# A change to a kernel

A Trainium2 kernel in raw Bass. Each change is traced through the code before it is run; then its result is given, and at the end why.

## The inputs

From the reference program:

~~~python
D_MODEL = 1024
BATCH = 1
SEQ = 256
DEPTH = 2
HEAD_DIM = 64
NSA_HEADS = 6
NSA_KV_GROUPS = 2
NSA_REP = NSA_HEADS // NSA_KV_GROUPS
N_BRANCH = 3
CMP_LEN = 32
CMP_STRIDE = 16
CMP_HIDDEN = 2 * HEAD_DIM
SEL_BLOCK = 64
SEL_TOP_N = 16
WINDOW = 512
NSA_Q_BLOCK = 32
MLA_HEADS = 5
MLA_Q_RANK = 256
MLA_KV_RANK = 128
MLA_NOPE_DIM = 64
MLA_ROPE_DIM = 32
MLA_V_DIM = 64
ATTN_Q_BLOCK = 128
RET_HEADS = 5
RET_CHUNK = 128
ROPE_THETA = 500000.0
PARTIAL_ROPE_DIM = HEAD_DIM // 4
RET_THETA = 10000.0
D_FF = 4 * D_MODEL
NORM_EPS = 1e-6
NEG_INF = -1e30
FORCE_SCORE = 1e9
NSA_Q_W = NSA_HEADS * HEAD_DIM
NSA_KV_W = NSA_KV_GROUPS * HEAD_DIM
NSA_GATE_W = NSA_HEADS * N_BRANCH
MLA_OUT_W = MLA_HEADS * MLA_V_DIM
RET_W = RET_HEADS * HEAD_DIM
MIX_WIDTH = NSA_Q_W + MLA_OUT_W + RET_W
IN_SIZES = (NSA_Q_W, NSA_KV_W, NSA_KV_W, NSA_KV_W, NSA_KV_W, NSA_KV_W, NSA_KV_W, NSA_GATE_W,
            MLA_Q_RANK, MLA_KV_RANK, MLA_ROPE_DIM, RET_W, RET_W, RET_W, RET_W)
CONV_K = 3
def setup_inputs(seed=0):
    out = dict(first_inputs(seed))
    for name, value in second_inputs(seed + 1).items():
        if name != "x":
            out[name + "_2"] = value
    return out
def setup_inputs(seed=0):
    import zlib
    import numpy as np
    out = dict(_drawn_inputs(seed))
    spreads = {}
    factors = {'cmp_pos_k': 8.0,
     'mla_q_norm': 8.0,
     'mla_kv_norm': 8.0,
     'ret_gn_gain': 6.011,
     'pool_scale_2': 3.314,
     'q_norm_w_2': 8.0,
     'k_norm_w_2': 8.0}
    for name, (base, spread) in spreads.items():
        noise = np.random.default_rng([zlib.crc32(name.encode()), seed]).standard_normal(out[name].shape)
        drawn = base * np.exp(spread * noise) if base else spread * noise
        out[name] = __import__('jax').numpy.asarray(drawn.astype(out[name].dtype))
    for name, factor in factors.items():
        out[name] = (out[name] * factor).astype(out[name].dtype)
    return out
~~~

## The kernel

This version passes the check below. Parts that the changes do not touch are left out, as marked.

~~~python
import concourse.bass as bass
from concourse import mybir
from contextlib import ExitStack
import numpy as np
F32 = mybir.dt.float32
I32 = mybir.dt.int32
F32R = mybir.dt.float32r
ALU = mybir.AluOpType
ACT = mybir.ActivationFunctionType
AX = mybir.AxisListType
P = 128
D = 1024
# ... lines 13 to 15 left out
LAYERS = 2
# ... lines 17 to 24 left out
F1 = D_FF1 // P
ATTN_HEADS = 8
# ... lines 27 to 32 left out
TILE = 2048
RING = 4
UNIT = TILE // 2
SPLIT = 4
assert KC * 256 == TILE
UNITS1 = ["q0", "q1", "q2", "ks", "kw", "kc", "vc", "cq0", "cq1", "ckv", "kpe", "rqa", "rqb", "rka", "rkb", "r4"]
ROPED1 = ["q0", "q1", "q2", "ks", "kw", "kc", "kpe", "rqa", "rqb", "rka", "rkb", "r4"]
UNITS2 = [f"q{b}" for b in range(4)] + [f"k{b}" for b in range(4)]
LATER2 = ["pa", "pb", "cua", "cub", "cba", "cbb", "cca", "ccb"]
MIXERS = ["P", "C", "A"]
# ... lines 43 to 55 stand in the diff
    [(UNITS2[2 * i], UNITS2[2 * i + 1]) for i in range(4)]
    + [("v", j) for j in range(2)]
    + [(LATER2[2 * i], LATER2[2 * i + 1]) for i in range(4)]
    + [("gate", j) for j in range(GATES // 2)]
    + [("mix", j) for j in range(KC // 2)]
    + [("wout", j) for j in range(4)]
    + [("gu", j) for j in range(F2)]
    + [("down", j) for j in range(KC * F2 // 16)]
)
T1, T2 = len(TILES1), len(TILES2)
WHOLE = ("cmpk", "cmpv", "small", "ada")
def last_user(tiles, t, half):
    kind, j = tiles[t]
    n = 2 * j + half if isinstance(j, int) else None
    if kind in ("tm", "v"):
        return f"{kind}{j}{TT - 1}"
    if kind in ("cmpk", "cmpv"):
# ... lines 73 to 75 left out
    if kind in ("wout", "up", "gate", "mix"):
        return {"wout": "wo", "up": "up", "gate": "g", "mix": "A"}[kind] + str(n)
    if kind == "gu":
        return ("gt", "up")[half] + str(j)
    if kind == "down":
        k = F1 if tiles is TILES1 else F2
        m = 8 * n + 7
        return f"dn{m // k}" + (f".{m % k}" if m % k != k - 1 else "")
    return (kind, j)[half]
def split_units(tiles):
    return [(t, half, last_user(tiles, t, half)) for t, (kind, _) in enumerate(tiles) if kind not in WHOLE
            for half in range(2)]
SU1, SU2 = split_units(TILES1), split_units(TILES2)
NU1, NU2 = len(SU1), len(SU2)
HEADS1 = [("slc", h) for h in range(NSA_HEADS)] + [("win", h) for h in range(NSA_HEADS)] \
    + [("mla", h) for h in range(MLA_HEADS)]
NH1, NH2 = len(HEADS1), ATTN_HEADS
def down_steps(kf):
    out = []
    for n in range(KC):
        for k in range(kf):
            if (n * kf + k) % 8 == 7 and k < kf - 1:
# ... lines 98 to 110 stand in the diff
        1: ["hidv", "mq0"],
        2: ["mq1", "rot_mq0", "mk0", "mk1"],
        3: ["mq2", "rot_mq1", "mk2", "mk3"],
        4: ["mq3", "rot_mq2", "mk4", "mv0", "kcc"],
        5: ["mq4", "rot_mq3", "mv1", "vbd"],
        6: ["rot_mq4", "cs0", "cs1"],
        7: ["rs0"],
        8: ["rs1", "ro0"],
# ... lines 119 to 123 left out
    return steps.get(i, [])
def order1():
    out = ["ss1"]
    for i, u in enumerate(UNITS1):
        out.append(u)
        if i >= 1 and UNITS1[i - 1] in ROPED1:
            out.append("rot_" + UNITS1[i - 1])
    out += ["ssq", "ssk"]
    for j in range(4):
        for t in range(TT):
            out.append(f"tm{j}{t}")
            if (j, t) == (0, 0):
                out.append("rot_r4")
    for i in range(NH1 + 2):
        out += behind1(i)
    out += [f"mt{c}" for c in range(KC)] + [f"wo{n}" for n in range(KC)] + ["ss2"]
    out += [f"up{n}" for n in range(F1)]
    return out + down_steps(F1)
def gates_at(i):
    steps = NH2 + 2
    return range(GATES * i // steps, GATES * (i + 1) // steps)
def order2():
    out = ["ss1"]
    for b in range(len(UNITS2) + 3):
        if b < 8:
            out.append(UNITS2[b])
        if 1 <= b < 9:
            out.append("ss_" + UNITS2[b - 1])
        if b >= 3:
            out.append("rot_" + UNITS2[b - 3])
# ... lines 154 to 160 left out
    for n in range(F2):
        out += [f"gt{n}", f"up{n}"]
    return out + down_steps(F2)
BANKS = 4
class Turns:
# ... lines 166 to 174 left out
    def full(self, name, layer):
        return layer * self.total + (self.base + self.at[name] + 1)
    def free(self, name, layer):
        b = self.bank(name)
        return layer * self.uses[b] + (self.free_base[b] + self.turn[name] // BANKS)
    def drained(self, name, layer):
        return self.free(name, layer) + 1
# ... lines 182 to 193 left out
N_CONST = _place(CONSTS, [("ident", 128), ("rotp", 128), ("rotm", 128), ("rotr", 128), ("half", 128), ("ones", 128),
# ... lines 195 to 202 left out
def constants():
# ... lines 204 to 207 left out
    def rotation(starts, half):
        m = np.zeros((P, P), np.float32)
        for s in starts:
            for i in range(half):
                m[s + half + i, s + i] = -1.0
                m[s + i, s + half + i] = 1.0
# ... lines 214 to 219 left out
    put("half", (i[:, None] // HD == i[None, :] // HD).astype(np.float32))
# ... lines 221 to 248 left out
def trn_kernel(nc, consts, vec1, vec2, once, pos, xin, stream, out):
    ctx = ExitStack()
    with ctx:
# ... lines 252 to 264 left out
        ring = sb("ring", [P, RING, TILE])
        x = sb("x", [P, KC, S])
        wH = sb("wH", [P, SPLIT, UNIT], F32R)
        wL = sb("wL", [P, SPLIT, UNIT], F32R)
# ... lines 269 to 271 left out
        BIG = 24 * S
        WORK = F1 * S * 2 - BIG
        region_at = nc.sbuf_base
        region = sb("region", [P, F1 * S * 2])
        def rounded(name, at, k):
            return nc.alloc_sbuf_tensor_at(name, [P, k, S], F32R, offset=region_at + 4 * at)
        aH, aL = rounded("aH", 0, F1), rounded("aL", F1 * S, F1)
        big = region[:, 0:BIG].rearrange("p (c s) -> p c s", s=S)
# ... lines 280 to 289 left out
        sq_h = nc.alloc_sbuf_tensor_at("sq_h", [P, KC, S], F32, offset=h_at)
# ... lines 291 to 335 left out
        modall = sb("modall", [P, LAYERS, 48])
        mod = sb("mod", [P, 48])
        mods = sb("mods", [P, 3, KC])
        adac = sb("adac", [P, 48])
        cb2 = onc[:, KC:KC + D]
        sm = sb("sm", [P, 2, 384])
        pr = sb("pr", [P, 2, 384])
        prT = sb("prT", [P, 2, 384])
        latsq3 = pr[:, :, :].rearrange("p a b -> p (a b)").rearrange("p (c s) -> p c s", c=3)
        nmax = sb("nmax", [P, NH1, 2])
# ... lines 346 to 356 stand in the diff
        fk = [big[:, 16 + 2 * j:18 + 2 * j, :].rearrange("p a s -> p (a s)")[:, 0:480]
              .rearrange("p (m g n) -> p m g n", m=16, g=2) for j in range(2)]
        xk = [big[:, 20 + 2 * j:22 + 2 * j, :] for j in range(2)]
        cqn = big[:, 3:6, :]
        acc = [bank(f"acc{i}") for i in range(BANKS)]
        ps_s = [bank(f"ps_s{i}") for i in range(2)]
        ps_t = bank("ps_t")
        ps_o = bank("ps_o")
# ... lines 365 to 376 left out
        got = [sem(f"got{i}") for i in range(RING)]
# ... lines 378 to 423 left out
        nmax_ready, p_ready = sem("nmax_ready"), sem("p_ready")
# ... lines 425 to 427 left out
        ada_dve, ada_pool, ada_act = sem("ada_dve"), sem("ada_pool"), sem("ada_act")
# ... lines 429 to 469 left out
        VISITS2 = [LAYERS * len([u for u in range(T1) if u % RING == s_]) for s_ in range(RING)]
# ... lines 471 to 473 left out
        LO2 = LAYERS * NU1
        def ro_all(k):
            return big[:, 3 * k:3 * k + 3, :].rearrange("p a s -> p (a s)")[:, 0:640]
# ... lines 477 to 479 left out
            return ro_all(1).rearrange("p (t f) -> p t f", t=TT)
        block = ctx.enter_context(nc.Block())
        @block.sync
        def _(sp):
            sp.dma_start(x[:], xin).then_inc(x_in, 16)
            sp.dma_start(cst[:], consts).then_inc(inputs_in, 16)
            def load(slot, at):
# ... lines 487 to 493 stand in the diff
                    n = max(u for u, (tile_, _, _) in enumerate(units) if tile_ == t)
                    sp.wait_ge(lo_ready, layer * len(units) + (lo_base + n + 1))
            def rest(tiles, turns, units, lo_base, layer, first):
                for t in range(RING, len(tiles)):
                    wait_free(tiles, turns, units, lo_base, layer, t - RING)
                    load(t % RING, first + t)
            def ahead(tiles, turns, units, lo_base, layer, first):
                n = len(tiles)
                for t in range(n - RING, n):
                    wait_free(tiles, turns, units, lo_base, layer, t)
                    load(t % RING, first + n + t % RING)
            sp.dma_start(v2all[:], vec2).then_inc(inputs_in, 16)
            for s_ in range(RING):
                load(s_, s_)
            with sp.Fori(0, LAYERS) as layer:
                rest(TILES1, A1, SU1, 0, layer, layer * T1)
                ahead(TILES1, A1, SU1, 0, layer, layer * T1)
            with sp.Fori(0, LAYERS - 1) as layer:
                rest(TILES2, A2, SU2, LO2, layer, layer * T2 + LAYERS * T1)
                ahead(TILES2, A2, SU2, LO2, layer, layer * T2 + LAYERS * T1)
            rest(TILES2, A2, SU2, LO2, LAYERS - 1, (LAYERS - 1) * T2 + LAYERS * T1)
            for c in range(0, KC, 2):
                sp.wait_ge(x_ready, X_FINAL + c + 2)
                sp.dma_start(out[:, c:c + 2, :], x[:, c:c + 2, :]).then_inc(stored, 16)
            sp.wait_ge(stored, 16 * KC // 2)
        @block.tensor
        def _(pe):
# ... lines 521 to 524 left out
            def enter(turns, layer, tiles, visits_base, units, lo_base):
                state.update(turns=turns, layer=layer, next=0, tiles=tiles, visits=visits_base, units=units,
                             lo_base=lo_base, unit=0)
            def open_acc(name):
                tn = state["turns"]
                assert tn.turn[name] == state["next"], name
                state["next"] += 1
                pe.wait_ge(acc_drained[tn.bank(name)], tn.free(name, state["layer"]))
                return acc[tn.bank(name)]
            def tile(kind, j):
                t = state["tiles"].index((kind, j))
                slot = t % RING
                n = len([u for u in range(len(state["tiles"])) if u % RING == slot])
                pe.wait_ge(got[slot], state["layer"] * (16 * n) + 16 * (state["visits"][slot] + t // RING + 1))
                return ring[:, slot, :]
            def next_unit():
                u = state["unit"]
                state["unit"] += 1
                pe.wait_ge(lo_ready, state["layer"] * len(state["units"]) + (state["lo_base"] + u + 1))
                return wH[:, u % SPLIT, :], wL[:, u % SPLIT, :]
            def split_product(out, w, y, first, last):
                pe.matmul(out, w[0], y[0], start=first, stop=False)
# ... lines 547 to 550 left out
            def project(name, y, h_base=None):
                wh, wl = blocks(next_unit())
                a = open_acc(name)
                for c in range(KC):
                    if h_base is not None:
                        pe.wait_ge(h_ready, state["layer"] * (2 * KC) + (h_base + c + 1))
# ... lines 557 to 569 left out
            def down(kf, ready, base):
                wh = wl = None
                for n in range(KC):
                    a = open_acc(f"dn{n}")
                    for k in range(kf):
# ... lines 575 to 577 left out
                        if n == 0:
                            pe.wait_ge(ready, state["layer"] * kf + (base + k + 1))
# ... lines 580 to 584 left out
            def sum_squares(name, base):
                sq = sq_in if name == "ss2" else sq_h
# ... lines 587 to 595 left out
            def drained(name):
                tn = state["turns"]
                pe.wait_ge(acc_drained[tn.bank(name)], tn.drained(name, state["layer"]))
            def attention(head, n, base, filler):
                L = state["layer"]
# ... lines 601 to 628 left out
            with pe.Fori(0, LAYERS) as L:
                enter(A1, L, TILES1, [0] * RING, SU1, 0)
                sum_squares("ss1", L * 8)
                def rot1(u):
                    drained(u)
                    i = UNITS1.index(u)
# ... lines 635 to 655 left out
                def hidden(kind):
                    j = ("k", "v").index(kind)
# ... lines 658 to 757 left out
                attention(head1, NH1, 0, others)
# ... lines 759 to 769 left out
                for n in range(F1):
                    project(f"up{n}", hs, KC if n == 0 else None)
                down(F1, a_ready, 0)
            enter(AF, 0, TILES2, VISITS2, SU2, LO2)
            sum_squares("ssf", LAYERS * 8)
            with pe.Fori(0, LAYERS) as L:
                enter(A2, L, TILES2, VISITS2, SU2, LO2)
                sum_squares("ss1", L * 8 + Q2)
                for b in range(len(UNITS2) + 3):
                    if b < 8:
                        project(UNITS2[b], hs, H2 if b == 0 else None)
                    if 1 <= b < 9:
                        pe.wait_ge(raw2_sq, L * 8 + b)
                        a = open_acc("ss_" + UNITS2[b - 1])
                        pe.matmul(a[:, 0:S], C("half"), sq2[:, b - 1, :], start=True, stop=True).then_inc(acc_full, 1)
# ... lines 785 to 802 left out
                attention(head2, NH2, LAYERS * NH1, gates)
# ... lines 804 to 812 left out
                for n in range(KC):
                    wh, wl = blocks(next_unit())
                    for name, first, k in (("P", 0, 2), ("C", 2, 2), ("A", 4, 4)):
                        a = open_acc(f"{name}{n}")
                        for c in range(first, first + k):
                            yh, yl = (y1H, y1L) if c < 4 else (y2H, y2L)
                            last = split_product(a[:, 0:S], (wh[:, c, :], wl[:, c, :]), (yh[:, c % 4, :], yl[:, c % 4, :]),
                                                 c == first, c == first + k - 1)
# ... lines 821 to 825 left out
                for n in range(F2):
                    project(f"gt{n}", hs, H2 + KC if n == 0 else None)
                    project(f"up{n}", hs)
# ... lines 829 to 832 left out
        def _(act):
# ... lines 834 to 837 left out
            for i in range(4):
                act.activation(sq_h[:, 2 * i:2 * i + 2, :], x[:, 2 * i:2 * i + 2, :], ACT.Square).then_inc(sq_ready, 1)
# ... lines 840 to 843 left out
            act.activation(ada_t, cb2, ACT.Tanh, scale=0.5).then_inc(ctanh, 1)
# ... lines 845 to 855 left out
            def take(tn, name, L, dst, rows=slice(0, P), n=S, func=ACT.Copy, **kw):
# ... lines 857 to 860 left out
            def round_h(count):
                for c in range(KC):
                    act.wait_ge(h_pre, count + (c + 1))
                    act.activation(hH[:, c, :], tmp4[c % 4], ACT.Copy).then_inc(hh_ready, 1)
            def out_and_norm(first_unit, x_count, tn, L):
                for n in range(KC):
                    feed(first_unit + n + 1 + SPLIT)
                    if n % 2 == 1:
# ... lines 869 to 874 stand in the diff
            def feed(count):
                tn, L = fed["tn"], fed["L"]
                for u in range(fed["next"], min(count, len(fed["units"]))):
                    t, half, _ = fed["units"][u]
                    slot = t % RING
                    if half == 0:
                        n = len([v for v in range(len(fed["tiles"])) if v % RING == slot])
                        act.wait_ge(got[slot], L * (16 * n) + 16 * (fed["visits"][slot] + t // RING + 1))
                    if u >= SPLIT:
                        act.wait_ge(acc_full, tn.full(fed["units"][u - SPLIT][2], L))
# ... lines 885 to 890 stand in the diff
                act.activation(ny[:, i, :], ny[:, i, :], ACT.Exp, scale=-0.5).then_inc(y_ready, 1)
            def down_squares(steps, x_count):
                release = {name: u for u, (_, _, name) in enumerate(fed["units"]) if name.startswith("dn")}
                for name in steps:
                    if "." not in name and int(name[2:]) % 2 == 1:
                        n = int(name[2:])
                        act.wait_ge(x_ready, x_count + (n + 1))
                        square_pair(n // 2, sq_h)
                    if name in release:
                        feed(release[name] + 1 + SPLIT)
            def attention(n, base, L, extra):
                for i in range(n + 1):
                    if i < n:
                        act.wait_ge(nmax_ready, L * n + (base + i + 1))
                        act.activation(pr[:, i % 2, 0:P], sm[:, i % 2, 0:P], ACT.Exp,
                                       bias=nmax[:, i, 0:1], accum_out=psumv[:, i, 0:1])
                        act.activation(pr[:, i % 2, P:3 * P], sm[:, i % 2, P:3 * P], ACT.Exp,
                                       bias=nmax[:, i, 1:2], accum_out=psumv[:, i, 1:2]).then_inc(p_ready, 1)
                    if i >= 1:
                        act.wait_ge(pt_full, L * n + (base + i))
                        act.activation(prT[:, (i - 1) % 2, :], ps_t[:, 0:3 * P], ACT.Copy).then_inc(pt_copied, 1)
                    extra(i)
            with act.Fori(0, LAYERS) as L:
                act.wait_ge(vec_ready, L + 1)
                feed_layer(A1, TILES1, SU1, 0, [0] * RING, L)
# ... lines 916 to 919 left out
                for i, u in enumerate(UNITS1):
                    take(A1, u, L, raw[:, i, :])
                    if u in ("cq0", "cq1", "ckv"):
                        k = ("cq0", "cq1", "ckv").index(u)
                        act.wait_ge(acc_drained[A1.bank(u)], A1.drained(u, L))
                        act.activation(latsq3[:, k, :], raw[:, i, :], ACT.Square).then_inc(latsq, 1)
                    feed(i + 1 + SPLIT)
                estimate(A1, "ssq", L, 0)
                estimate(A1, "ssk", L, 1)
                for j in range(4):
                    for t in range(TT):
                        take(A1, f"tm{j}{t}", L, tokm[:, t, 256 * j:256 * j + TM_W[j]], n=TM_W[j])
                    feed(min(16 + 2 * (j + 1) + SPLIT, 24))
                act.wait_ge(acc_drained[A1.bank("tm11")], A1.drained("tm11", L))
# ... lines 934 to 942 stand in the diff
                        act.activation(gel[:, 1, 0:60], gel[:, 1, 0:60], ACT.Exp, scale=-2.0 * GELU_C).then_inc(ge, 1)
                    if i == 7:
                        act.wait_ge(csub, L + 1)
                        act.activation(pc[:], pc[:], ACT.Exp).then_inc(cexp, 1)
                    if i == 8:
                        act.activation(rgx_(), tokm[:, :, RG:RG + 320], ACT.Tanh, scale=0.5).then_inc(gexp, 1)
                    for name in behind1(i) + [n for n in behind1(i - 1) if n[:2] == "ro" and n[:3] != "rot"]:
# ... lines 950 to 960 left out
                        elif name[:2] == "ro" and name[:3] != "rot" and name in behind1(i - 1):
                            a = full(A1, name, L)
                            act.activation(ro_(n), a[:, 0:2 * HD].rearrange("p (t d) -> p t d", t=TT), ACT.Copy)\
# ... lines 964 to 968 left out
                    ada(i)
                attention(NH1, 0, L, behind)
                feed(24 + SPLIT // 2)
                for c in range(KC):
                    a = full(A1, f"mt{c}", L)
                    act.activation(hH[:, c, :], a[:, 0:S], ACT.Copy).then_inc(tH_ready, 1)
                feed(24 + SPLIT)
                out_and_norm(24, L * (2 * KC), A1, L)
                round_h(L * (2 * KC) + KC)
                for n in range(F1):
                    a = full(A1, f"up{n}", L)
                    if n >= 4:
                        act.wait_ge(a_ready, L * F1 + (n - 3))
                    act.activation(r4[n % 4], a[:, 0:S], ACT.Relu).then_inc(acc_drained[A1.bank(f"up{n}")], 1)
# ... lines 983 to 988 stand in the diff
            for i in range(4):
                act.wait_ge(x_ready, LAYERS * 2 * KC + 2 * i + 2)
                square_pair(i, sq_h)
            end_layer()
            with act.Fori(0, LAYERS) as L:
                act.wait_ge(vec_ready, L + (LAYERS + 1))
                feed_layer(A2, TILES2, SU2, LO2, VISITS2, L)
# ... lines 996 to 1021 left out
                for b in range(2):
                    act.wait_ge(ycf_ready, L * 2 + (b + 1))
                    act.activation(y1H[:, 2 + b, :], yc[:, b, :], ACT.Copy).then_inc(ycH_ready, 1)
                def gates(i):
                    for n in gates_at(i):
                        take(A2, f"g{n}", L, big[:, n, :], func=ACT.Tanh, scale=0.5)
                        feed(20 + n + 1 + SPLIT)
                attention(NH2, LAYERS * NH1, L, gates)
                gates(NH2 + 1)
                for c in range(4):
                    a = full(A2, f"yt{c}", L)
                    act.activation(y2H[:, c, :], a[:, 0:S], ACT.Copy).then_inc(tH_ready, 1)
                for n in range(KC):
                    feed(44 + n + 1 + SPLIT)
                    act.wait_ge(mg_ready, L * KC + (n + 1))
                    act.activation(hH[:, n, :], merged[:, n % 4, :], ACT.Copy).then_inc(mgH_ready, 1)
                out_and_norm(52, L * (2 * KC) + X2, A2, L)
                round_h(L * (2 * KC) + (H2 + KC))
                for n in range(F2):
# ... lines 1041 to 1046 left out
                    act.activation(aH[:, n, :], pair2[n % 2], ACT.Copy).then_inc(a2H_ready, 1)
# ... lines 1048 to 1051 left out
        def _(dve):
# ... lines 1053 to 1061 left out
            TTN, TSC, STT = nc.vector.tensor_tensor, nc.vector.tensor_scalar, nc.vector.scalar_tensor_tensor
            dve.wait_ge(inputs_in, 16 * 5)
            posf, ang, k, r = big[:, 0:2, :], big[:, 2:6, :], big[:, 6:10, :], big[:, 10:14, :]
# ... lines 1065 to 1077 left out
            link(STT(r, k, -c1, ang, ALU.mult, ALU.add))
            link(STT(r, k, -c2, r, ALU.mult, ALU.add))
            link(STT(r, k, -c3, r, ALU.mult, ALU.add))
            lim = 3.1415925
            TSC(trig[:, 1, :, :], r, lim, -lim, ALU.min, ALU.max).then_inc(trig_arg, 1)
            link(STT(k, r, -1.0, r, ALU.mult, ALU.max))
            TSC(trig[:, 0, :, :], k, -1.0, float(np.pi / 2), ALU.mult, ALU.add).then_inc(trig_arg, 1)
            dve.wait_ge(ctanh, 1)
            link(STT(cb2, ada_t, 1.0, cb2, ALU.add, ALU.mult))
            dve.wait_ge(trig_ready, 2)
            end_layer()
# ... lines 1089 to 1097 stand in the diff
                    dve.wait_ge(hi_ready, fed["L"] * len(fed["units"]) + (fed["lo_base"] + u + 1))
# ... lines 1099 to 1104 stand in the diff
                for c in range(KC + 1):
                    if c < KC:
                        last = STT(tmp4[c % 4], x[:, c, :], gain(c), rstd[:], ALU.mult, ALU.mult)
                        if shift is not None:
                            link(last)
                            last = TSC(tmp4[c % 4], tmp4[c % 4], shift(c), None, ALU.add)
                        last.then_inc(h_pre, 1)
                    if c >= 1:
                        dve.wait_ge(hh_ready, count + c)
                        rest_of(hL[:, c - 1, :], tmp4[(c - 1) % 4], hH[:, c - 1, :]).then_inc(h_ready, 1)
            def last_product(steps, units, turns, L, evac):
                release = {name: u for u, (_, _, name) in enumerate(units) if name.startswith("dn")}
                for name in steps:
# ... lines 1118 to 1124 left out
            def refine(i, count, v=None, y=None, t=None, dst=None):
# ... lines 1126 to 1129 left out
                link(TTN(t, y, y, ALU.mult))
                link(STT(t, v, -0.5, t, ALU.mult, ALU.mult))
                link(STT(dst, t, 1.5, y, ALU.add, ALU.mult))
            def rope(tn, name, L, src, tab, outs, signal, rows=slice(0, P)):
                turn_of_rope[0] ^= 1
                tc, ts = tcs[:, turn_of_rope[0], :], tss[:, turn_of_rope[0], :]
                TTN(tc[rows, :], src, trig[rows, 0, tab, :], ALU.mult)
                a = full(tn, "rot_" + name, L)
                TTN(ts[rows, :], a[rows, 0:S], trig[rows, 1, tab, :], ALU.mult)\
                    .then_inc(acc_drained[tn.bank("rot_" + name)], 1)
                dve.wait_ge(acc_drained[tn.bank("rot_" + name)], tn.drained("rot_" + name, L))
                for dst, part in outs:
                    last = TTN(dst, tc[part, :], ts[part, :], ALU.add)
                last.then_inc(signal, 1)
            def scores(i, n, base, L, scale):
                if i >= 2:
                    dve.wait_ge(p_ready, L * n + (base + i - 1))
                dve.wait_ge(s_full, L * n + (base + i + 1))
                STT(sm[:, i % 2, :], ps_s[i % 2][:, 0:384], scale, C("mask"), ALU.mult, ALU.add).then_inc(s_drained, 1)
                dve.wait_ge(s_drained, L * n + (base + i + 3))
                nc.vector.tensor_reduce(nmax[:, i, 0:1], sm[:, i % 2, 0:P], AX.X, ALU.max, negate=True)
                nc.vector.tensor_reduce(nmax[:, i, 1:2], sm[:, i % 2, P:3 * P], AX.X, ALU.max, negate=True)\
                    .then_inc(nmax_ready, 1)
            with dve.Fori(0, LAYERS) as L:
# ... lines 1154 to 1160 stand in the diff
                refine(0, None)
                norm_out(lambda c: V1("ln1", c), None, L * (2 * KC))
                feed(SPLIT)
                def rope1_block(u):
                    i = UNITS1.index(u)
                    dve.wait_ge(acc_drained[A1.bank(u)], A1.drained(u, L))
                    allr = slice(0, P)
                    if u == "kpe":
# ... lines 1169 to 1181 left out
                def shifted(src, j):
# ... lines 1183 to 1187 left out
                    for g in range(2):
# ... lines 1189 to 1192 left out
                        TTN(part[:, 0:8, :], a0, pos_[:, 0:8].unsqueeze(2).to_broadcast([P, 8, N_CMP]), ALU.add)
                        last = TTN(part[:, 8:16, :], a1, pos_[:, 8:16].unsqueeze(2).to_broadcast([P, 8, N_CMP]), ALU.add)
# ... lines 1195 to 1206 left out
                for c in range(2):
                    STT(cqn[:, c, :], raw[:, 7 + c, :], V1("qn", c), rstd[:], ALU.mult, ALU.mult).then_inc(lat_ready, 1)
                dve.wait_ge(y_ready, L * Y1 + 3)
                refine(1, None)
                STT(cqn[:, 2, :], raw[:, 9, :], V1("kvn", 0), rstd[:], ALU.mult, ALU.mult).then_inc(lat_ready, 1)
# ... lines 1212 to 1219 left out
                def output(i):
                    kind, hh = HEADS1[i]
                    dve.wait_ge(p_ready, L * NH1 + (i + 1))
                    link(nc.vector.reciprocal(coef[:, i, :], psumv[:, i, :]))
                    if kind != "mla":
                        b = 3 * hh + (1 if kind == "slc" else 2)
                        link(TTN(coef[:, i, :].unsqueeze(2), coef[:, i, :].unsqueeze(2), gate[:, :, b:b + 1], ALU.mult))
                    dve.wait_ge(o_full, L * NH1 + (i + 1))
                    for t in range(TT):
                        o = ps_o[:, 64 * t:64 * t + 64]
                        if kind != "win":
                            m = mixed[:, t, 384 + 64 * hh:448 + 64 * hh] if kind == "mla" else \
                                mixed[:, t, 64 * hh:64 * hh + 64]
                            last = TSC(m, o, coef[:, i, t:t + 1], None, ALU.mult)
                        else:
# ... lines 1235 to 1248 stand in the diff
                    if hh >= 2:
                        dve.wait_ge(acc_full, A1.full(f"ro{hh - 2}", L))
                    TTN(w[:, 0:S], a[:, 0:S], decay[:, hh, :], ALU.mult)
                    TTN(w[:, S:S + P], a[:, S:S + P], decay[:, hh, 0:P], ALU.mult).then_inc(rw_ready, 1)
                    dve.wait_ge(rw_ready, L * RET_HEADS + (hh + 1))
                    dve.sem_inc(acc_drained[A1.bank(f"rs{hh}")], 1)
                o10 = ro_all(0).rearrange("p (h d) -> p h d", d=HD)
                s10 = gn_squares.rearrange("p (h d) -> p h d", d=HD)
                gx_ = rgx_()
                bg = lambda v: v.unsqueeze(2).to_broadcast([P, 10, HD])
                def gelu_argument():
# ... lines 1260 to 1262 left out
                    link(TTN(gu, gx, gx, ALU.mult))
                    link(TSC(gu, gu, 0.044715, 1.0, ALU.mult, ALU.add))
                    TTN(gu, gu, gx, ALU.mult).then_inc(ge, 1)
                def gelu():
# ... lines 1267 to 1271 left out
                    for j in range(2):
                        last = TTN(hid[:, j, :].rearrange("p (g n) -> p g n", g=2)[:, :, 0:N_CMP],
# ... lines 1274 to 1291 left out
                def mask_values():
                    a = full(A1, "vbd", L)
                    TTN(vbd[0:96, :].rearrange("p (h d) -> p h d", h=NSA_HEADS),
# ... lines 1295 to 1300 left out
                def compressed_softmax():
                    split = lambda v: v.rearrange("p (t g n) -> p g t n", t=TT, g=2)
                    for g in range(2):
                        a = full(A1, f"cs{g}", L)
                        STT(split(pc)[:, g, :, :], a[:, 0:96].rearrange("p (t n) -> p t n", t=TT), HD ** -0.5,
# ... lines 1306 to 1308 left out
                    TTN(pc3, pc3, bc(cst12[:, 0, :]), ALU.subtract).then_inc(csub, 1)
                def compressed_weights():
                    dve.wait_ge(cexp, L + 1)
                    link(TTN(pc[:], pc[:], C("ckeep"), ALU.mult))
# ... lines 1313 to 1316 left out
                    link(TTN(cst12[:, 2, :].rearrange("p (t h) -> p t h", t=TT),
                             cst12[:, 2, :].rearrange("p (t h) -> p t h", t=TT), g4[:, :, :, 0], ALU.mult))
                    TTN(pc3, pc3, bc(cst12[:, 2, :]), ALU.mult).then_inc(pc_ready, 1)
                def add_compressed():
                    dve.wait_ge(o_drained, L * NH1 + 11)
                    for t in range(TT):
                        a = full(A1, f"co{t}", L)
                        TTN(mixed[:, t, 0:384], a[:, 0:384], mixed[:, t, 0:384], ALU.add)\
# ... lines 1325 to 1346 left out
                def group_norm(i):
# ... lines 1348 to 1351 left out
                    if i == 14:
                        link(TTN(o10, o10, bg(gnst[:, 1, :]), ALU.subtract))
                        link(TTN(s10, o10, o10, ALU.mult))
# ... lines 1355 to 1357 left out
                    if i == 12:
                        dve.wait_ge(gexp, L * 2 + 2)
                        link(STT(gx_, gx_, 1.0, tokm[:, :, RG:RG + 320], ALU.add, ALU.mult))
                    if i == 13:
                        link(TTN(gx_, gx_, V1("gn").unsqueeze(1).to_broadcast([P, TT, 320]), ALU.mult))
                    if i == 17:
                        dve.wait_ge(gn_y, L + 1)
                        refine(0, None, gnst[:, 2, :], gnst[:, 3, :], gnst[:, 4, :], gnst[:, 5, :])
                        link(TTN(o10, o10, bg(gnst[:, 5, :]), ALU.mult))
                    if i == 17:
                        link(STT(mixed[:, :, 704:1024], ro_all(0).rearrange("p (t f) -> p t f", t=TT), 0.5, gx_,
                                 ALU.mult, ALU.mult))
                for i in range(NH1 + 2):
                    if i < NH1:
                        scores(i, NH1, 0, L, scale1(i))
                    if i >= 2:
# ... lines 1374 to 1380 stand in the diff
                dve.sem_inc(mixed_ready, 1)
                for c in range(KC):
                    dve.wait_ge(tH_ready, L * KC + (c + 1))
                    rest_of(hL[:, c, :], psum_of(A1, f"mt{c}")[:, 0:S], hH[:, c, :])\
                        .then_inc(acc_drained[A1.bank(f"mt{c}")], 1)
                feed(24 + SPLIT)
                for n in range(KC):
                    a = full(A1, f"wo{n}", L)
                    TTN(x[:, n, :], a[:, 0:S], x[:, n, :], ALU.add).then_inc(x_ready, 1)
# ... lines 1390 to 1398 stand in the diff
                norm_out(lambda c: V1("ln2", c), None, L * (2 * KC) + KC)
                for n in range(F1):
                    dve.wait_ge(acc_drained[A1.bank(f"up{n}")], A1.drained(f"up{n}", L))
                    link(TTN(tmp4[n % 4], r4[n % 4], r4[n % 4], ALU.mult))
                    dve.wait_ge(aH_ready, L * F1 + (n + 1))
                    rest_of(aL[:, n, :], tmp4[n % 4], aH[:, n, :]).then_inc(a_ready, 1)
                    feed(32 + n + 1 + SPLIT)
                def evac(n):
                    a = full(A1, f"dn{n}", L)
# ... lines 1408 to 1413 stand in the diff
            dve.wait_ge(y_ready, YF + 1)
            refine(0, None)
            for c in range(KC):
                STT(x[:, c, :], x[:, c, :], onc[:, c:c + 1], rstd[:], ALU.mult, ALU.mult).then_inc(x_ready, 1)
            dve.wait_ge(x_ready, X2)
            end_layer()
            with dve.Fori(0, LAYERS) as L:
# ... lines 1421 to 1427 stand in the diff
                link(STT(mod[:], modall[:, L, :], 0.5, V2("bada"), ALU.mult, ALU.add))
                link(STT(mods[:, 0, :], mod[:, 8:16], 1.0, V2("n1"), ALU.add, ALU.mult))
                link(STT(mods[:, 1, :], mod[:, 32:40], 1.0, V2("n2"), ALU.add, ALU.mult))
                link(TSC(mods[:, 2, :], mod[:, 16:24], 0.5, None, ALU.mult))
                mean_square(A2, "ss1", L, 0, D)
                feed(2)
                dve.wait_ge(y_ready, L * Y2N + (Y2 + 1))
                refine(0, None)
                norm_out(lambda c: mods[:, 0, c:c + 1], lambda c: mod[:, c:c + 1], L * (2 * KC) + H2)
                feed(SPLIT)
                for b in range(len(UNITS2) + 3):
                    if 1 <= b < 9:
                        mean_square(A2, "ss_" + UNITS2[b - 1], L, (b - 1) % 2, HD)
                    if 2 <= b < 10:
# ... lines 1442 to 1444 left out
                        STT(qk2[:, j, :], raw[:, j, :], V2("qn" if j < 4 else "kn", 0), rstd[:], ALU.mult, ALU.mult)\
# ... lines 1446 to 1454 left out
                for i, u in enumerate(LATER2):
                    if u[:2] == "cc":
# ... lines 1457 to 1460 left out
                        TTN(cv[:, b, 2:2 + S], a[:, 0:S], cu[:, b, :], ALU.mult).then_inc(acc_drained[A2.bank(u)], 1)
                        dve.wait_ge(acc_drained[A2.bank(u)], A2.drained(u, L))
                        link(TSC(tc, cv[:, b, 2:2 + S], V2("conv", 4 + b), None, ALU.mult))
                        link(STT(tc, cv[:, b, 1:1 + S], V2("conv", 2 + b), tc, ALU.mult, ALU.add))
                        link(STT(tc, cv[:, b, 0:S], V2("conv", b), tc, ALU.mult, ALU.add))
                        TTN(yc[:, b, :], tc, cb[:, b, :], ALU.mult).then_inc(ycf_ready, 1)
                    feed(12 + i + 1 + SPLIT)
                for b in range(2):
                    dve.wait_ge(ypH_ready, L * 2 + (b + 1))
                    STT(y1L[:, b, :], psum_of(A2, f"pw{b}")[:, 0:S], V2("pscale", b), y1H[:, b, :].bitcast(F32),
# ... lines 1471 to 1474 left out
                def output(i):
                    dve.wait_ge(p_ready, L * NH2 + (LAYERS * NH1 + i + 1))
                    link(nc.vector.reciprocal(coef[:, i, :], psumv[:, i, :]))
                    dve.wait_ge(o_full, L * NH2 + (LAYERS * NH1 + i + 1))
# ... lines 1479 to 1484 left out
                for i in range(NH2 + 2):
                    if i < NH2:
                        scores(i, NH2, LAYERS * NH1, L, HD ** -0.5)
# ... lines 1488 to 1491 left out
                dve.wait_ge(o_drained, L * NH2 + (LAYERS * NH1 + NH2 + 1))
# ... lines 1493 to 1498 left out
                for n in range(KC + 1):
                    if n < KC:
                        mg = merged[:, n % 4, :]
                        for m, name in enumerate(MIXERS):
                            a = full(A2, f"{name}{n}", L)
                            dst = tc if m else mg
                            STT(dst, big[:, KC * m + n, :], 1.0, a[:, 0:S], ALU.add, ALU.mult)\
                                .then_inc(acc_drained[A2.bank(f"{name}{n}")], 1)
                            dve.wait_ge(acc_drained[A2.bank(f"{name}{n}")], A2.drained(f"{name}{n}", L))
                            if m == 1:
                                link(TTN(mg, mg, tc, ALU.add))
                            if m == 2:
                                TTN(mg, mg, tc, ALU.add).then_inc(mg_ready, 1)
# ... lines 1512 to 1515 left out
                for n in range(KC):
                    a = full(A2, f"wo{n}", L)
                    STT(x[:, n, :], a[:, 0:S], mods[:, 2, n:n + 1], x[:, n, :], ALU.mult, ALU.add).then_inc(x_ready, 1)
# ... lines 1519 to 1525 left out
                for n in range(F2):
                    dve.wait_ge(tanh_ready, L * F2 + (n + 1))
                    g = psum_of(A2, f"gt{n}")
                    STT(tmp4[n % 4], r4[n % 4], 1.0, g[:, 0:S], ALU.add, ALU.mult)\
# ... lines 1530 to 1532 left out
                    u = full(A2, f"up{n}", L)
                    STT(pair2[n % 2], tmp4[n % 4], 0.5, u[:, 0:S], ALU.mult, ALU.mult).then_inc(aT_ready, 1)
                    dve.wait_ge(aT_ready, L * F2 + (n + 1))
                    dve.sem_inc(acc_drained[A2.bank(f"up{n}")], 1)
# ... lines 1537 to 1539 left out
                def evac(n):
                    a = full(A2, f"dn{n}", L)
                    STT(x[:, n, :], a[:, 0:S], mod[:, 40 + n:41 + n], x[:, n, :], ALU.mult, ALU.add).then_inc(x_ready, 1)
                    dve.wait_ge(x_ready, L * (2 * KC) + (X2 + KC + n + 1))
                    dve.sem_inc(acc_drained[A2.bank(f"dn{n}")], 1)
                last_product(down_steps(F2), SU2, A2, L, evac)
                end_layer()
        @block.gpsimd
        def _(pool):
            own = [0]
            def link(ins):
                own[0] += 1
                ins.then_inc(pool_step, 1)
# ... lines 1553 to 1565 stand in the diff
                w0 = 16
                for b, u in enumerate(("pa", "pb")):
                    pool.wait_ge(acc_drained[A2.bank(u)], A2.drained(u, L))
                    for j in range(2 if b == 0 else 4):
                        src, dst = (up_[:, b, :] if j == 0 else sw[:, (j - 1) % 2 * 2 + 1, :]), sw[:, j % 2 * 2 + 1, :]
                        link(TTN(dst[:, w0:w0 + S], src[:, w0:w0 + S], src[:, w0 - 2 ** j:w0 - 2 ** j + S], ALU.add))
                    lo, hi = sw[:, 1, :], sw[:, 3, :]
                    res = sw[:, 2 * b, w0:w0 + S]
                    TTN(res[0:64, :], lo[0:64, w0:w0 + S], invc[0:64, b, :], ALU.mult)
                    link(TTN(res[64:128, :], hi[64:128, w0:w0 + S], invc[64:128, b, :], ALU.mult))
                    link(TTN(res, res, up_[:, b, w0:w0 + S], ALU.subtract))
# ... lines 1577 to 1589 left out
def _stream(i):
    out = np.zeros((LAYERS * (T1 + T2), P, TILE), np.float32)
    for l in range(LAYERS):
# ... lines 1593 to 1596 left out
        cols.update(kc=np.r_[384:512], vc=np.r_[512:640], ks=np.r_[640:768], kw=np.r_[896:1024],
# ... lines 1598 to 1602 left out
        for t, (kind, j) in enumerate(TILES1):
            o = out[l * T1 + t]
# ... lines 1605 to 1617 left out
            elif kind in ("wout", "up"):
# ... lines 1619 to 1621 left out
            elif kind == "ada":
# ... lines 1623 to 1629 left out
        cols.update({f"k{b}": np.r_[1536 + P * b:1536 + P * b + P] for b in range(4)})
# ... lines 1631 to 1633 left out
        for t, (kind, j) in enumerate(TILES2):
            o = out[LAYERS * T1 + l * T2 + t]
# ... lines 1636 to 1654 left out
def kernel(**inputs):
# ... lines 1656 to 1697 left out
    got = r.results[0]["out"]
    return np.ascontiguousarray(got.transpose(1, 0, 2).reshape(D, S).T)[None]
~~~

## The check

Each version is built for the chip and then run in the instruction-level simulator with its race detector on. The run must end, and the outputs must be finite and agree with the reference within bounds. A version can fail by a data race, a semaphore race, a deadlock, NaN or inf, wrong values, a read of memory that it has not written, or a refusal by the build. The simulator fills memory that was never written with NaN and refuses most reads of bytes that still belong to an earlier tile.

## Change 1, to the kernel above

~~~diff
--- before.py
+++ after.py
@@ -43,13 +43,21 @@
 VS, VW, GT, RV, RG = 0, 128, 256, 274, 594
 TM1 = 914
 TM_W = [256, 256, 256, TM1 - 768]
+N_ADA, ADA_ATTENTION = 24, 14
+def _up_tiles():
+    out = []
+    for j in range(F1 // 2):
+        out.append(("up", j))
+        if 3 <= j < 3 + N_ADA - ADA_ATTENTION:
+            out.append(("ada", ADA_ATTENTION + j - 3))
+    return out
 TILES1 = (
     [(UNITS1[2 * i], UNITS1[2 * i + 1]) for i in range(8)]
     + [("tm", j) for j in range(4)]
     + [("cmpk", 0), ("cmpv", 0), ("small", 0)]
-    + [("ada", j) for j in range(24)]
+    + [("ada", j) for j in range(ADA_ATTENTION)]
     + [("wout", j) for j in range(4)]
-    + [("up", j) for j in range(F1 // 2)]
+    + _up_tiles()
     + [("down", j) for j in range(2 * KC)]
 )
 TILES2 = (
@@ -98,13 +106,13 @@
                 out.append(f"dn{n}.{k}")
         out.append(f"dn{n}")
     return out
-N_ADA = 24
 def ada_at(i):
     first, steps = 6, NH1 - 6
     if i < first:
         return range(i // 2, (i + 1) // 2)
     i = min(i, NH1)
-    return range(3 + (N_ADA - 3) * (i - first) // steps, min(N_ADA, 3 + (N_ADA - 3) * (i + 1 - first) // steps))
+    return range(3 + (ADA_ATTENTION - 3) * (i - first) // steps,
+                 min(ADA_ATTENTION, 3 + (ADA_ATTENTION - 3) * (i + 1 - first) // steps))
 def behind1(i):
     steps = {
         0: ["hidk"],
@@ -346,11 +354,9 @@
         psumv = sb("psumv", [P, NH1, 2])
         coef = sb("coef", [P, NH1, 2])
         ada_t = big[:, 0:4, :].rearrange("p c s -> p (c s)")
-        ada_v = sq_h[:, 4:8, :].rearrange("p c s -> p (c s)")
         flat = lambda v: v.rearrange("p c s -> p (c s)")
         decayed = [flat(sq_h[:, 0:4, :])[:, 640:1024], flat(big[:, 6:8, :])[:, 0:384]]
         gn_squares = flat(sq_h[:, 0:3, :])[:, 0:640]
-        ada_p = [big[:, 8 + 4 * j:12 + 4 * j, :].rearrange("p c s -> p (c s)") for j in range(2)]
         sq2 = big[:, 8:16, :]
         raw = big[:, 0:16, :]
         mixed = big[:, 16:24, :].rearrange("p a s -> p (a s)").rearrange("p (t f) -> p t f", t=TT)
@@ -487,7 +493,7 @@
                 sp.dma_start(ring[:, slot, :], stream[at]).then_inc(got[slot], 16)
             def wait_free(tiles, turns, units, lo_base, layer, t):
                 if tiles[t][0] == "ada":
-                    sp.wait_ge(ada_pool, layer * N_ADA + (tiles[t][1] + 1))
+                    sp.wait_ge(ada_act, layer * N_ADA + (tiles[t][1] + 1))
                 elif tiles[t][0] in WHOLE:
                     sp.wait_ge(acc_full, turns.full(last_user(tiles, t, 1), layer))
                 else:
@@ -869,6 +875,11 @@
                         act.wait_ge(x_ready, x_count + (n + 1))
                         square_pair(n // 2, sq_in)
                 estimate(tn, "ss2", L, 0)
+            def ada_sum(j, L):
+                act.wait_ge(ada_pool, L * N_ADA + (j + 1))
+                slot = TILES1.index(("ada", j)) % RING
+                products = ring[:, slot, UNIT:2 * UNIT]
+                act.activation(products, products, ACT.Copy, accum_out=adac[:, 2 * j + 1:2 * j + 2]).then_inc(ada_act, 1)
             fed = {}
             def feed_layer(tn, tiles, units, lo_base, visits, L):
                 fed.update(tn=tn, tiles=tiles, units=units, visits=visits, L=L, next=0)
@@ -885,6 +896,9 @@
                     act.activation(wH[:, u % SPLIT, :], ring[:, slot, half * UNIT:(half + 1) * UNIT], ACT.Copy)\
                         .then_inc(hi_ready, 1)
                     fed["next"] = u + 1
+                    kind, j = fed["tiles"][min(t + 1, len(fed["tiles"]) - 1)]
+                    if half == 1 and kind == "ada" and j > ADA_ATTENTION:
+                        ada_sum(j - 1, L)
             def estimate(tn, name, L, i):
                 act.wait_ge(acc_drained[tn.bank(name)], tn.drained(name, L))
                 link(act.activation(ny[:, i, :], nv[:, i, :], ACT.Ln))
@@ -934,9 +948,7 @@
                 act.activation(gate, tokm[:, :, GT:GT + 18], ACT.Exp, scale=-1.0).then_inc(gexp, 1)
                 def ada(i):
                     for j in ada_at(i - 1) if i >= 1 else ():
-                        act.wait_ge(ada_pool, L * N_ADA + (j + 1))
-                        act.activation(ada_p[j % 2], ada_p[j % 2], ACT.Copy, accum_out=adac[:, 2 * j + 1:2 * j + 2])\
-                            .then_inc(ada_act, 1)
+                        ada_sum(j, L)
                 def behind(i):
                     if i == 3:
                         act.wait_ge(ge, L * 2 + 1)
@@ -983,6 +995,7 @@
                     act.wait_ge(acc_drained[A1.bank(f"up{n}")], A1.drained(f"up{n}", L))
                     act.activation(aH[:, n, :], r4[n % 4], ACT.Square).then_inc(aH_ready, 1)
                     feed(32 + n + 1 + SPLIT)
+                ada_sum(N_ADA - 1, L)
                 down_squares(down_steps(F1), L * (2 * KC) + KC)
                 end_layer()
             estimate(AF, "ssf", 0, 0)
@@ -1089,9 +1102,16 @@
             def full(tn, name, L):
                 dve.wait_ge(acc_full, tn.full(name, L))
                 return psum_of(tn, name)
+            def ada(j, L):
+                slot = TILES1.index(("ada", j)) % RING
+                n = len([u for u in range(T1) if u % RING == slot])
+                dve.wait_ge(got[slot], L * (16 * n) + 16 * (TILES1.index(("ada", j)) // RING + 1))
+                products = ring[:, slot, 0:UNIT]
+                STT(products, products, 1.0, cb2, ALU.mult, ALU.mult, accum_out=adac[:, 2 * j:2 * j + 1])\
+                    .then_inc(ada_dve, 1)
             fed = {}
-            def feed_layer(units, lo_base, L):
-                fed.update(units=units, lo_base=lo_base, L=L, next=0)
+            def feed_layer(tiles, units, lo_base, L):
+                fed.update(tiles=tiles, units=units, lo_base=lo_base, L=L, next=0)
             def feed(count):
                 for u in range(fed["next"], min(count, len(fed["units"]))):
                     t, half, _ = fed["units"][u]
@@ -1099,6 +1119,9 @@
                     TTN(wL[:, u % SPLIT, :], ring[:, t % RING, half * UNIT:(half + 1) * UNIT],
                         wH[:, u % SPLIT, :].bitcast(F32), ALU.subtract).then_inc(lo_ready, 1)
                     fed["next"] = u + 1
+                    kind, j = fed["tiles"][min(t + 1, len(fed["tiles"]) - 1)]
+                    if half == 1 and kind == "ada" and j >= ADA_ATTENTION:
+                        ada(j, fed["L"])
             def rest_of(dst, src, hi):
                 return TTN(dst, src, hi.bitcast(F32), ALU.subtract)
             def norm_out(gain, shift, count):
@@ -1154,7 +1177,7 @@
                 own[0] = 0
                 nc.vector.tensor_copy(v1[:], v1all[:, L, :]).then_inc(vec_ready, 1)
                 dve.wait_ge(vec_ready, L + 1)
-                feed_layer(SU1, 0, L)
+                feed_layer(TILES1, SU1, 0, L)
                 mean_square(A1, "ss1", L, 0, D)
                 feed(2)
                 dve.wait_ge(y_ready, L * Y1 + 1)
@@ -1235,14 +1258,6 @@
                             m = mixed[:, t, 64 * hh:64 * hh + 64]
                             last = STT(m, o, coef[:, i, t:t + 1], m, ALU.mult, ALU.add)
                     last.then_inc(o_drained, 1)
-                def ada(j):
-                    t = TILES1.index(("ada", j))
-                    n = len([u for u in range(T1) if u % RING == t % RING])
-                    dve.wait_ge(got[t % RING], L * (16 * n) + 16 * (t // RING + 1))
-                    if j >= 1:
-                        dve.wait_ge(ada_dve, L * N_ADA + j)
-                    STT(ada_v, ring[:, t % RING, 0:UNIT], 1.0, cb2, ALU.mult, ALU.mult, accum_out=adac[:, 2 * j:2 * j + 1])\
-                        .then_inc(ada_dve, 1)
                 def decay_scores(hh):
                     a = full(A1, f"rs{hh}", L)
                     w = decayed[hh % 2]
@@ -1374,7 +1389,7 @@
                         output(i - 2)
                     others(i)
                     for j in ada_at(i):
-                        ada(j)
+                        ada(j, L)
                     if i == NH1:
                         feed(24 + SPLIT // 2)
                 dve.wait_ge(o_drained, L * NH1 + (NH1 + 1))
@@ -1390,9 +1405,6 @@
                     dve.wait_ge(x_ready, L * (2 * KC) + (n + 1))
                     dve.sem_inc(acc_drained[A1.bank(f"wo{n}")], 1)
                     feed(24 + n + 1 + SPLIT)
-                dve.wait_ge(ada_act, L * N_ADA + N_ADA)
-                dve.wait_ge(ada_dve, L * N_ADA + N_ADA)
-                nc.vector.tensor_copy(modall[:, L, :], adac[:])
                 mean_square(A1, "ss2", L, 0, D)
                 dve.wait_ge(y_ready, L * Y1 + 4)
                 refine(0, None)
@@ -1408,6 +1420,9 @@
                     TTN(x[:, n, :], a[:, 0:S], x[:, n, :], ALU.add).then_inc(x_ready, 1)
                     dve.wait_ge(x_ready, L * (2 * KC) + (KC + n + 1))
                     dve.sem_inc(acc_drained[A1.bank(f"dn{n}")], 1)
+                dve.wait_ge(ada_act, L * N_ADA + N_ADA)
+                dve.wait_ge(ada_dve, L * N_ADA + N_ADA)
+                nc.vector.tensor_copy(modall[:, L, :], adac[:])
                 last_product(down_steps(F1), SU1, A1, L, evac)
                 end_layer()
             mean_square(AF, "ssf", 0, 0, D)
@@ -1421,7 +1436,7 @@
                 own[0] = 0
                 nc.vector.tensor_copy(v2[:], v2all[:, L, :]).then_inc(vec_ready, 1)
                 dve.wait_ge(vec_ready, L + (LAYERS + 1))
-                feed_layer(SU2, LO2, L)
+                feed_layer(TILES2, SU2, LO2, L)
                 nc.vector.memset(up_[:, :, 0:16], 0.0)
                 nc.vector.memset(sw[:, :, 0:16], 0.0)
                 nc.vector.memset(cv[:, :, 0:2], 0.0).then_inc(pad_ready, 1)
@@ -1553,13 +1568,11 @@
                 pool.wait_ge(pool_step, own[0])
             TTN = nc.gpsimd.tensor_tensor
             with pool.Fori(0, LAYERS) as L:
-                pool.wait_ge(nmax_ready, L * NH1 + 1)
                 for j in range(N_ADA):
-                    if j >= 2:
-                        pool.wait_ge(ada_act, L * N_ADA + (j - 1))
                     pool.wait_ge(ada_dve, L * N_ADA + (j + 1))
                     t = TILES1.index(("ada", j))
-                    TTN(ada_p[j % 2], ring[:, t % RING, UNIT:2 * UNIT], cb2, ALU.mult).then_inc(ada_pool, 1)
+                    products = ring[:, t % RING, UNIT:2 * UNIT]
+                    TTN(products, products, cb2, ALU.mult).then_inc(ada_pool, 1)
             with pool.Fori(0, LAYERS) as L:
                 own[0] = 0
                 pool.wait_ge(pad_ready, L + 1)
~~~

### Trace

1. Hunks in order.
 - `TILES1`: ada tiles 0..13 stay before wout; ada 14..23 are interleaved after up 3..12 by `_up_tiles`.
 - `ada_at`: now ends at 14.
 - `ada_v`, `ada_p` removed; products go in place into the ring slots.
 - SP `wait_free`: an ada tile is freed by `ada_act`, formerly by `ada_pool`.
 - ACT: new `ada_sum`, called from `feed`, from attention, and once after the up loop.
 - DVE: `ada(j, L)` moves up, writes its own half of the slot and is called from `feed`; `feed_layer` takes tiles.
 - DVE: the `modall` copy and its two waits move to just before `last_product`.
 - Pool: no `nmax_ready` wait and no `ada_act` wait; it multiplies in place.

2. Tile numbers. Units take 0..7, tm 8..11, cmpk/cmpv/small 12..14, ada0..13 take 15..28, wout 29..32, up0..3 take 33..36. Then ada14 is 37, up4 is 38, ada15 is 39, and so on up to up12 = 54 and ada23 = 55. Next are up13..15 = 56..58 and down from 59. D_FF1's own definition is left out, but 16 down tiles hold 32 units of 8 blocks each, 256 = KC * F1, so F1 = 32. T1 stays 8+4+3+14+4+26+16 = 75.

3. Unit numbers. ada tiles are in `WHOLE`, so SU1 is unchanged: 0..15 units, 16..23 tm, 24..31 wout, 32..63 up, 64..95 down. The constants 24 and 32 in the feed calls still match. Unit 64 is half 0 of down0, tile 59.

4. In-place products: can an engine read or overwrite a slot too early? DVE waits `got[slot]`, writes columns 0..1023 and increments `ada_dve`. Pool waits `ada_dve` at j+1, writes columns 1024..2047 and increments `ada_pool`. ACT waits `ada_pool` at j+1, rewrites Pool's half and increments `ada_act`. SP refills after `ada_act` at j+1. Pool's own wait on `ada_dve` puts DVE's write in that chain too. The slot is ordered from load to refill, and Pool's removed `ada_act` wait protected only the old `ada_p` buffers.

5. Pool reads `cb2` with no `nmax_ready` wait. Its first operation waits `ada_dve` >= 1, whose increment comes from a DVE instruction on the same `cb2`, after the setup that ends in DVE's `trig_ready` wait. Covered.

6. Attention part. `ada_at(16)` is range(3+11*10//11, min(14, 3+11)) = {13}, and i=17 gives an empty range. ACT runs `ada(i)` for i = 0..17 over `ada_at(i-1)`, so it sums 0..13. wout tile 29 needs ada10 freed and tile 32 needs ada13 freed; ACT has summed both before `feed(24 + SPLIT // 2)`. No stall.

7. First trips of the mixed part. ACT at up iteration n calls `feed(32 + n + 1 + SPLIT)`, which reaches unit 36+n. Unit 39 (up3 half 1) comes at n=3; the next tile is ada14 and `j > ADA_ATTENTION` is false, so there is no sum. DVE at n=3 runs `ada(14)`; tile 37 needs tile 33 (up0) free, which units 32 and 33 gave earlier. At n=5 ACT feeds unit 41 (up4 half 1) and runs `ada_sum(14)`; Pool needs only `ada_dve` 15. It proceeds.

8. Middle trip. up8 half 1 is unit 49, at n=13. ACT runs `ada_sum(18)`, whose DVE product came with unit 47 at n=11. Tile 45 (ada18) needed tile 41 (ada16) freed, which ACT summed with unit 45 at n=9. The ring moves on.

9. Last trips. up12 half 1 is unit 57, at n=21. The next tile is ada23, so DVE runs `ada(23)` and ACT runs `ada_sum(22)`, bringing `ada_act` to 23 in layer 0. After up13, up14 and up15 the next tiles are up14, up15 and down0, so `kind == "ada"` is false and `feed` never calls `ada_sum(23)`. The sole call is `ada_sum(N_ADA - 1, L)` after the `for n in range(F1)` loop.

10. Does anything inside that loop need ada23's slot back? Slot 3 holds tile 55. SP loads tile 59 in `rest` only after `wait_free(..., t - RING)` with t - RING = 55. That tile is ada, so SP executes `sp.wait_ge(ada_act, layer * N_ADA + 24)`. At n=28 ACT calls `feed(32 + 28 + 1 + 4)` = `feed(65)`, which processes u=64: t=59, half 0, slot 3. It executes `act.wait_ge(got[slot], ...)` for 16 * (59 // 4 + 1) = 240. Slot 3 has received tiles 3, 7, ..., 55, which is 14 loads and 224.

11. Could another increment release either side? `ada_act` is incremented only in `ada_sum` in the printed code, and the 24th increment lies behind ACT's blocked wait in ACT's own program order. The load of tile 59 is the only one that can take `got[3]` to 240, and SP is blocked before issuing it. `ada_pool` has already reached 24, but SP no longer waits on it; the old condition would have let SP go. The cycle is SP waits for ACT's sum 23, ACT waits for SP's tile 59. Each engine has its own instruction stream, synchronised only through semaphores (the Trainium skill, "Trainium Architecture — The Big Picture"), so nothing skips past ACT's wait.

12. Can ACT reach the sum some other way, for example with unit 64 skipped? `fed["next"]` is 64 after n=27 (`feed(64)`), and the min with the 96 units does not cut 65. The preceding acc_full wait for unit 60 concerns up28, which PE can finish: its units 60..63 come from tiles 57 and 58, free of the cycle. So the stop lies at n=28, before the ACT loop ends.

13. Remaining places. The `modall` copy waits for 24 on both counters and would be satisfied only after the blocked sum; `adac` columns are disjoint between DVE and ACT. In layer 2 no tile is ada, so the new `feed` test does nothing.

14. Weighing: the in-place ring traffic is ordered by the chain in step 4, and no earlier race shows in the printed lines. The circular wait of steps 10 to 12 is certain on every schedule in layer 0, at up iteration 28. The forecast is a hang with ACT on `got[3]` and SP on `ada_act`, followed by PE and DVE starving.

Verdict before the run: it deadlocks (chance of passing: 3 in 100).

### Result

The version deadlocked.

~~~text
DeadlockException: Deadlock detected!
simulate(): machine quiescent with 8 timeline(s) still parked — deadlock:
  Core 0: SP waits for ACT, ACT waits for SP.
  The program has branches, so an instruction said to be still to come may never run.
  Core 0: SP is stuck at I-14599 (FusedRegOps, just before kernel.py:493): ada_act (Sem166) is 23 and must be >= 24. ACT I-8900 (Activation, kernel.py:882) adds 1 on each pass of its loop, and ACT is stuck in that loop at I-9642; 23 more instructions would add to it.
  Core 0: ACT is stuck at I-9642 (EventSemaphore, just before kernel.py:896): got3 (Sem104) is 224 and must be >= 240. SP I-114 (DMACopy, kernel.py:493) adds 16 on each pass of its loop, and SP is stuck in that loop at I-14599; 46 more instructions would add to it.
  Core 0: DVE is stuck at I-12473 (TensorTensor, kernel.py:1119): hi_ready (Sem119) is 64 and must be >= 65. ACT I-8619 (Activation, kernel.py:896) adds 1 on each pass of its loop, and ACT is stuck in that loop at I-9642; 221 more instructions would add to it.
  Core 0: PL is stuck at I-14389 (TensorTensor, kernel.py:1575): ada_dve (Sem164) is 24 and must be >= 25. DVE I-11415 (TensorScalarPtr, kernel.py:1110) adds 1 on each pass of its loop, and DVE is stuck in that loop at I-12473; 23 more instructions would add to it.
  Core 0: PE is stuck at I-14628 (FusedRegOps, just before kernel.py:552): lo_ready (Sem120) is 64 and must be >= 65. DVE I-11065 (TensorTensor, ker
~~~

## Trying a fix

Steps 9 to 12 found this. The message's ACT line (got3 224, needs 240) is `feed(65)` wanting tile 59; its SP line (ada_act 23, needs 24) awaits `ada_sum(23)`, placed after the loop. The sum must precede up iteration 28; 23 keeps the lag of two.

~~~diff
--- before.py
+++ after.py
@@ -996,5 +996,6 @@
                     act.activation(aH[:, n, :], r4[n % 4], ACT.Square).then_inc(aH_ready, 1)
                     feed(32 + n + 1 + SPLIT)
-                ada_sum(N_ADA - 1, L)
+                    if n == 23:
+                        ada_sum(N_ADA - 1, L)
                 down_squares(down_steps(F1), L * (2 * KC) + KC)
                 end_layer()
~~~

DVE issues `ada(23)` at n=21, once ada21 has been summed at n=19, so Pool's 24th product needs nothing from ACT beyond n=23. ACT then raises `ada_act` to 24 five iterations before it needs tile 59. The count per layer stays 24 and the sums stay in order. What remains is a risk that down or layer 2, never reached before, hides a race; the slot's chain of waits makes that small. Chance of passing: 88 in 100.

The patched version passed the check.

The run confirms that placing sum 23 at n = 23 ends the deadlock; the patched version was not run on a chip. The patch cures the fault and adds no wait. All ten moved ada tiles and the in-place products stay. The literal 23 is tied to the tile order: a new place for the last ada tile may need a new number. The printed code shows no other sum placed this way.

## Why change 1 failed

An increment that frees a ring slot must stand, in its engine's program order, before that engine's first wait for the load that reuses the slot. The rule comes from the code's own waits. Before the change SP waited on `ada_pool`, which Pool raised in its own stream, and ACT summed every ada tile in its attention part, before the up loop. The debugging page of the Trainium skill lists an unsatisfiable set of semaphore waits as a cause of hangs, so a chip would hang too (not run).

The trace in hindsight. The trace's forecast was right, and steps 9 to 11 decided it.

Step 12 has one false phrase: "The preceding acc_full wait for unit 60". In `feed` the `got[slot]` wait stands first and the `acc_full` wait follows it, so ACT never reached the latter for unit 64. The conclusion stands.

Step 5 rests partly on left-out DVE setup lines. The patched version has the same Pool reads of `cb2` and the same in-place products, so its pass settles the doubts of steps 4 and 5 for the simulator only.

To carry over. When a ring slot's release is moved to another engine, check that every tile's release, the last one's included, comes, in that engine's program order, before its first wait for the load that reuses the slot.
